# A change to a kernel

A Trainium2 kernel in Tile. Each change is traced through the code before it is run; then its result is given, and at the end why.

## The inputs

From the reference program:

~~~python
D_MODEL = 2048
BATCH = 1
SEQ = 512
DEPTH = 2
MIX_WIDTH = D_MODEL
EPS = 1e-6
BLOCK = 128
NEG = -1e30
SWA_WIDTH = MIX_WIDTH // 2
SWA_HEAD_DIM = 64
SWA_Q_HEADS = SWA_WIDTH // SWA_HEAD_DIM
SWA_KV_HEADS = 2
SWA_GROUP = SWA_Q_HEADS // SWA_KV_HEADS
WINDOW = 128
MLA_WIDTH = MIX_WIDTH - SWA_WIDTH
MLA_V_DIM = 128
MLA_HEADS = MLA_WIDTH // MLA_V_DIM
MLA_NOPE_DIM = 128
MLA_ROPE_DIM = 64
MLA_QK_DIM = MLA_NOPE_DIM + MLA_ROPE_DIM
Q_LORA_RANK = 384
KV_LORA_RANK = 256
ROPE_THETA = 10000.0
A_Q = SWA_Q_HEADS * SWA_HEAD_DIM
A_KV = SWA_KV_HEADS * SWA_HEAD_DIM
A_GATE = SWA_WIDTH
B_GATE = MLA_WIDTH
IN_WIDTH = A_Q + 2 * A_KV + A_GATE + Q_LORA_RANK + KV_LORA_RANK + MLA_ROPE_DIM + B_GATE
kernel_name = "hybrid_swa_sink_alibi_mla_gated_trunk"
_drawn_inputs = setup_inputs
def setup_inputs(seed: int = 0) -> dict:
    key = jax.random.key(seed)
    ks = jax.random.split(key, 11)
    f32 = jnp.float32
    x = jax.random.normal(ks[0], (BATCH, SEQ, D_MODEL), f32)
    attn_norm_g = 1.0 + 0.02 * jax.random.normal(ks[1], (DEPTH, D_MODEL), f32)
    w_in = jax.random.normal(ks[2], (DEPTH, D_MODEL, IN_WIDTH), f32) * D_MODEL ** -0.5
    swa_sinks = 0.5 * jax.random.normal(ks[3], (DEPTH, SWA_Q_HEADS), f32)
    q_a_norm_g = 1.0 + 0.02 * jax.random.normal(ks[4], (DEPTH, Q_LORA_RANK), f32)
    kv_a_norm_g = 1.0 + 0.02 * jax.random.normal(ks[5], (DEPTH, KV_LORA_RANK), f32)
    w_q_b = jax.random.normal(ks[6], (DEPTH, Q_LORA_RANK, MLA_HEADS * MLA_QK_DIM), f32) * Q_LORA_RANK ** -0.5
    w_kv_b = jax.random.normal(ks[7], (DEPTH, KV_LORA_RANK, MLA_HEADS * (MLA_NOPE_DIM + MLA_V_DIM)), f32) * KV_LORA_RANK ** -0.5
    w_out = jax.random.normal(ks[8], (DEPTH, MIX_WIDTH, D_MODEL), f32) * MIX_WIDTH ** -0.5
    final_norm_g = 1.0 + 0.02 * jax.random.normal(ks[9], (D_MODEL,), f32)
    return {"x": x, "attn_norm_g": attn_norm_g, "w_in": w_in, "swa_sinks": swa_sinks,
            "q_a_norm_g": q_a_norm_g, "kv_a_norm_g": kv_a_norm_g, "w_q_b": w_q_b,
            "w_kv_b": w_kv_b, "w_out": w_out, "final_norm_g": final_norm_g}
def setup_inputs(seed=0):
    import zlib
    import numpy as np
    out = dict(_drawn_inputs(seed))
    spreads = {}
    factors = {'attn_norm_g': 7.417,
     'swa_sinks': 11.348,
     'q_a_norm_g': 8.0,
     'kv_a_norm_g': 8.0,
     'final_norm_g': 7.753}
    for name, (base, spread) in spreads.items():
        noise = np.random.default_rng([zlib.crc32(name.encode()), seed]).standard_normal(out[name].shape)
        drawn = base * np.exp(spread * noise) if base else spread * noise
        out[name] = __import__('jax').numpy.asarray(drawn.astype(out[name].dtype))
    for name, factor in factors.items():
        out[name] = (out[name] * factor).astype(out[name].dtype)
    return out
~~~

## The kernel

This version passes the check below. Parts that the changes do not touch are left out, as marked.

~~~python
from contextlib import ExitStack
import numpy as np
import concourse.bass as bass
import concourse.tile as tile
from concourse import mybir
from concourse.masks import make_identity
from concourse._compat import with_exitstack
F32 = mybir.dt.float32
F32R = mybir.dt.float32r
I32 = mybir.dt.int32
AF = mybir.ActivationFunctionType
ALU = mybir.AluOpType
P = 128
D = 2048
S = 512
L = 2
NB = S // P
KT = D // P
EPS = 1e-6
NEG = -1e30
SWA_H = 16
SWA_D = 64
MLA_H = 8
QLR = 384
KVLR = 256
ROPE = 64
MLA_SCALE = 192 ** -0.5
SLOPES = [2.0 ** (-8.0 * (h + 1) / SWA_H) for h in range(SWA_H)]
NBLK = 83
WBUF = 4
RBUF = 3
AHEAD = 3
SAHEAD = 6
LAG = 14
TDMA = 3
NWARM = 3
RLEAD = 9
RSTEPS = (8, 3)
BLOCKS = {1: (0, 0), 2: (1, 0), 3: (1, 1)}
SUMS = {5: 0, 6: 1, 7: 2, 4: 3}
STAGE = {1: "A", 7: "A", 5: "B", 6: "B", 2: "D", 4: "D", 3: "C"}
FILLS = ([3, 6, 8, 8, 8, 8, 2, 2, 1, 4], [2, 4, 6, 9, 8, 7, 1, 4, 1, 4])
@with_exitstack
def trunk_kernel(ctx: ExitStack, tc, xT, x, g_in, w_lr, w_in, sinks, g_q, g_kv, w_qn, w_qr, w_kv, w_out, g_fin,
                 cos, sin, dist, tri, cmask, qscale, islope, out):
    nc = tc.nc
    const = ctx.enter_context(tc.tile_pool(name="const", bufs=1))
    blkp = ctx.enter_context(tc.tile_pool(name="blkp", bufs=NBLK))
    wp = ctx.enter_context(tc.tile_pool(name="wp", bufs=WBUF))
    small = ctx.enter_context(tc.tile_pool(name="small", bufs=6))
    rp = ctx.enter_context(tc.tile_pool(name="rp", bufs=1))
    dram = ctx.enter_context(tc.tile_pool(name="dram", bufs=1, space=bass.MemoryType.DRAM))
    psum = ctx.enter_context(tc.tile_pool(name="psum", bufs=8, space=bass.MemoryType.PSUM))
    def blk(dt=F32):
        return blkp.tile([P, S], dt, tag="blk", name="blk")
    def bank():
        return psum.tile([P, S], F32, tag="ps", name="ps")
    def sm4(n=NB):
        return small.tile([P, 8], F32, tag="sm", name="sm", bufs=32)[:, :n]
    def load_const(src, shape, name, eng=None):
        t = const.tile(shape, F32, name=name)
        (eng or nc.gpsimd).dma_start(t, src)
        return t
    g_in_sb = load_const(g_in, [P, L, KT], "g_in_sb", nc.sync)
    ident = const.tile([P, P], F32, name="ident")
    make_identity(nc, ident)
    ones = const.tile([P, P], F32, name="ones")
    nc.vector.memset(ones, 1.0)
    ones_r = const.tile([P, P], F32R, name="ones_r")
    nc.vector.tensor_copy(ones_r, ones)
    warm = const.tile([P, 1], F32, name="warm")
    nc.scalar.activation(warm, ones[:, 0:1], AF.Tanh)
    wsrc = blk()
    nc.vector.memset(wsrc, 0.0)
    wps = bank()
    for _ in range(NWARM):
        nc.tensor.matmul(wps, lhsT=ones, rhs=wsrc, start=True, stop=True)
    g_q_sb = load_const(g_q, [P, L, 3], "g_q_sb")
    g_kv_sb = load_const(g_kv, [P, L, 2], "g_kv_sb")
# ... lines 80 to 87 left out
    sdiv_sb = const.tile([P, L, SWA_H], F32, name="sdiv_sb")
    nc.vector.tensor_tensor(out=sdiv_sb, in0=sink_sb.rearrange("p (l h) -> p l h", l=L),
                            in1=isl_sb[:, None, :].broadcast_to([P, L, SWA_H]), op=ALU.mult)
    x_scr = dram.tile([S, D], F32, name="x_scr")
    t_scr = [dram.tile([4, 2, 4, P, 1024], F32, name=f"t_scr{l}") for l in range(L)]
    def split(src, hi, lo):
        nc.scalar.copy(hi, src)
        nc.vector.tensor_tensor(out=lo, in0=src, in1=hi.bitcast(F32), op=ALU.subtract)
    def split_scaled(src, g, hi, lo):
        nc.scalar.activation(hi, src, AF.Copy, scale=g)
        nc.vector.scalar_tensor_tensor(out=lo, in0=src, scalar=g, in1=hi.bitcast(F32), op0=ALU.mult, op1=ALU.subtract)
    def mm3(ps, lh, ll, rh, rl, first, last):
        nc.tensor.matmul(ps, lhsT=lh, rhs=rh, start=first, stop=False)
        nc.tensor.matmul(ps, lhsT=lh, rhs=rl, start=False, stop=False)
        nc.tensor.matmul(ps, lhsT=ll, rhs=rh, start=False, stop=last)
    def load_weight(src, n):
        raw = blk()
        nc.sync.dma_start(raw[:, :n], src)
        return raw, n
    def split_weight(rn):
        raw, n = rn
        hi, lo = blk(F32R), blk(F32R)
        split(raw[:, :n], hi[:, :n], lo[:, :n])
        return hi, lo
    def rsqrt(v, n):
        hx = sm4(n)
        nc.vector.tensor_scalar(out=hx, in0=v, scalar1=-0.5, scalar2=None, op0=ALU.mult)
        sh = small.tile([P, 8], I32, tag="shi", name="shi", bufs=2)[:, :n]
# ... lines 116 to 126 left out
    def token_sums(ps, col, accs, t0=0, n=NB):
        for tb in range(n):
            for i, a in enumerate(accs):
                nc.tensor.matmul(ps[:, col + tb:col + tb + 1], lhsT=a[:, (t0 + tb) * P:(t0 + tb + 1) * P], rhs=ones[:, 0:1],
                                 start=i == 0, stop=i == len(accs) - 1)
    def spread(r, n=NB):
        rh = small.tile([P, NB], F32R, tag="rh", name="rh", bufs=2)[:, :n]
# ... lines 134 to 144 left out
    def square_into(acc, src, first):
        if first:
            nc.scalar.activation(acc, src, AF.Square)
        else:
            sq = blk()[:, :src.shape[1]]
            nc.scalar.activation(sq, src, AF.Square)
            nc.gpsimd.tensor_tensor(out=acc, in0=acc, in1=sq, op=ALU.add)
    def mean_rsqrt(accs, t0=0, n=NB):
        ps = bank()
        token_sums(ps, 0, accs, t0, n)
        v = sm4(n)
        nc.vector.tensor_scalar(out=v, in0=ps[:, :n], scalar1=1.0 / D, scalar2=EPS, op0=ALU.mult, op1=ALU.add)
        return rsqrt(v, n)
    def root_rsqrt(v, n):
        t, y, a, b, y2, hx = (sm4(n) for _ in range(6))
        nc.scalar.activation(t, v, AF.Sqrt)
        nc.vector.tensor_scalar(out=hx, in0=v, scalar1=-0.5, scalar2=None, op0=ALU.mult)
        nc.vector.reciprocal(y, t)
        nc.vector.tensor_tensor(out=a, in0=y, in1=y, op=ALU.mult)
        nc.vector.tensor_tensor(out=b, in0=a, in1=hx, op=ALU.mult)
        nc.vector.scalar_tensor_tensor(out=y2, in0=b, scalar=1.5, in1=y, op0=ALU.add, op1=ALU.mult)
        return y2
    class Piece:
        def __init__(self, src, c, tile_):
            self.src, self.c, self.t = src, c, tile_
            self.hl = None
        def load(self):
            o = (self.c % 2) * 512
            if o == 0:
                raw = wp.tile([P, 1024], F32, tag="wraw", name="wraw", bufs=RBUF)
                nc.sync.dma_start(raw, self.src[self.c // 2])
                self.t.raw = raw
            else:
                raw = self.t.raw
            hi = wp.tile([P, 512], F32R, tag="whi", name="whi")
            lo = wp.tile([P, 512], F32R, tag="wlo", name="wlo")
            split(raw[:, o:o + 512], hi, lo)
            self.hl = (hi, lo)
        def ready(self):
            return all(self.t.acts[self.c * 4 + j] is not None for j in range(4))
        def step(self, j):
            kt = self.c * 4 + j
            hi, lo = self.hl
            s = slice(j * P, (j + 1) * P)
            a = self.t.acts[kt]
            if kt == 0:
                self.t.ps = bank()
            mm3(self.t.ps, hi[:, s], lo[:, s], a[0], a[1], kt == 0, kt == KT - 1)
            if kt == KT - 1:
                self.t.fin(self.t.ps)
        n = 4
        ahead = AHEAD
    class Dense:
        def __init__(self, acts, fin):
            self.acts, self.fin = acts, fin
        def pieces(self, src):
            return [Piece(src, c, self) for c in range(4)]
    class Low:
        n = 1
        ahead = AHEAD
        def __init__(self, l, kt, st, first, last):
            self.l, self.kt, self.st, self.first, self.last = l, kt, st, first, last
        def load(self):
            raw = wp.tile([P, 1024], F32, tag="wraw", name="wraw", bufs=RBUF)
            nc.sync.dma_start(raw[:, :704], w_lr[self.l, self.kt])
            hi, lo, hb, lb = (wp.tile([P, 512], F32R, tag=t, name=t) for t in ("whi", "wlo", "whi", "wlo"))
            split(raw[:, 0:512], hi, lo)
            nc.scalar.copy(hb[:, 0:192], raw[:, 512:704])
            nc.vector.tensor_tensor(out=lb[:, 0:128], in0=raw[:, 512:640], in1=hb[:, 0:128].bitcast(F32), op=ALU.subtract)
            nc.vector.tensor_tensor(out=hb[:, 192:256], in0=raw[:, 640:704], in1=hb[:, 128:192].bitcast(F32), op=ALU.subtract)
            self.hl = (hi, lo, hb, lb)
        def ready(self):
            return self.st["acts"][self.kt] is not None
        def step(self, j):
            st, kt = self.st, self.kt
            if self.first:
                st["ps"] = [bank() for _ in range(6)]
            hi, lo, hb, lb = self.hl
            ah, al = st["acts"][kt]
            ps = st["ps"]
            for i in range(4):
                s = slice(i * P, (i + 1) * P)
                mm3(ps[i], hi[:, s], lo[:, s], ah, al, self.first, self.last)
            mm3(ps[4], hb[:, :P], lb[:, :P], ah, al, self.first, self.last)
            nc.tensor.matmul(ps[5], lhsT=hb[:, P:2 * P], rhs=ah, start=self.first, stop=False)
            nc.tensor.matmul(ps[5], lhsT=hb[:, P:2 * P], rhs=al, start=False, stop=self.last)
    class Prod:
        n = 2
        ahead = SAHEAD
        def __init__(self, st, g, q, k, first, last, toks=(0, 1)):
            self.st, self.g, self.q, self.k, self.first, self.last, self.toks = st, g, q, k, first, last, toks
            self.n = len(toks)
            self.mate = None
            self.pair = False
            self.keep = False
        def src(self):
            st, g, kk = self.st, self.g, self.k // 2
            if self.q in BLOCKS:
                a, b = BLOCKS[self.q]
                return w_out[st.l, a, b, g, kk]
            return t_scr[st.l][SUMS[self.q], g, kk]
        def load(self):
            need(self.st, STAGE[self.q], self.k)
            o = (self.k % 2) * 512
            if self.mate is not None:
                raw = self.mate.raw
            else:
                raw = wp.tile([P, 1024], F32, tag="wraw", name="wraw", bufs=RBUF)
                if self.pair:
                    nc.sync.dma_start(raw, self.src())
                    self.raw = raw
                else:
                    nc.sync.dma_start(raw[:, o:o + 512], self.src()[:, o:o + 512])
            if self.keep or self.k % 2:
                hi, lo = blk(F32R), blk(F32R)
            else:
                hi = wp.tile([P, 512], F32R, tag="whi", name="whi")
                lo = wp.tile([P, 512], F32R, tag="wlo", name="wlo")
            split(raw[:, o:o + 512], hi, lo)
            self.hl = (hi, lo)
        def ready(self):
            return (self.q, self.k) in self.st.S
        def step(self, j):
            st, s = self.st, self.toks[j]
            new = self.first and self.q != 3
            if new:
                st.acc_ps[self.q, self.g, s] = bank()
            ps = st.acc_ps[5 if self.q == 3 else self.q, self.g, s]
            sh, sl = st.S[self.q, self.k]
            t = slice(s * P, (s + 1) * P)
            hi, lo = self.hl
            kw = dict(skip_group_check=True)
            nc.tensor.matmul(ps, lhsT=sh[:, t], rhs=hi, start=new, stop=False, **kw)
            nc.tensor.matmul(ps, lhsT=sh[:, t], rhs=lo, start=False, stop=False, **kw)
            nc.tensor.matmul(ps, lhsT=sl[:, t], rhs=hi, start=False, stop=self.last, **kw)
            if self.last:
                prod_fin(st, self.g, self.q, s)
    class Trans:
        n = 1
        ahead = AHEAD
        def __init__(self, st, kt):
            self.st, self.kt = st, kt
        def load(self):
            pass
        def ready(self):
            while late and not all((t, self.kt // 4) in self.st.xt for t in range(NB)):
                late.pop(0)[1]()
            return True
        def step(self, j):
            st, kt = self.st, self.kt
            c = (kt % 4) * P
            ps = bank()
            for t in range(NB):
                nc.tensor.transpose(ps[:, t * P:(t + 1) * P], st.xt[t, kt // 4][:, c:c + P], identity=ident)
            hi, lo = blk(F32R), blk(F32R)
            split_scaled(ps, g_in_sb[:, st.l, kt:kt + 1], hi, lo)
            st.acts[kt] = (hi, lo)
    stream = []
    pos = {"i": 0, "j": 0, "loaded": 0, "n": 0}
    late, tlist = [], [[] for _ in range(L)]
    def later(fn, lag=LAG):
        late.append((pos["n"] + lag, fn))
    def run_late(all_=False):
        while late and (all_ or late[0][0] <= pos["n"]):
            late.pop(0)[1]()
    def sums_after(l, t, n=TDMA):
        if tlist[l]:
            g = small.tile([P, 1], F32, tag="gate", name="gate", bufs=2)
            nc.gpsimd.tensor_tensor(out=g, in0=t[:, 0:1], in1=t[:, 0:1], op=ALU.add)
        for _ in range(min(n, len(tlist[l]))):
            tlist[l].pop(0)()
    def plan_sums(l):
        def cp(dst, src):
            tlist[l].append(lambda: nc.gpsimd.dma_start(dst, src))
        def add(dst, src):
            tlist[l].append(lambda: nc.gpsimd.dma_start(dst, src, accum_op=ALU.add, max_dma_last_dim=1024))
        t, b = t_scr[l], w_out[l]
        for g in range(2):
            for kk in range(4):
                cp(t[0, g, kk], b[0, 0, g, kk])
                cp(t[2, g, kk], b[0, 1, g, kk])
                add(t[0, g, kk], b[0, 1, g, kk])
                add(t[2, g, kk], b[1, 1, g, kk])
                cp(t[1, g, kk], t[0, g, kk])
                add(t[1, g, kk], b[1, 1, g, kk])
                cp(t[3, g, kk], t[1, g, kk])
                add(t[3, g, kk], b[1, 0, g, kk])
    def prefetch(upto):
        while pos["loaded"] < min(upto, len(stream)):
            stream[pos["loaded"]].load()
            pos["loaded"] += 1
    def fill(n):
        while n > 0 and pos["i"] < len(stream):
            it = stream[pos["i"]]
            if pos["j"] == 0:
                prefetch(pos["i"] + 1 + it.ahead)
            if not it.ready():
                return
            it.step(pos["j"])
            n -= 1
            pos["n"] += 1
            run_late()
            pos["j"] += 1
            if pos["j"] == it.n:
                pos["j"] = 0
                pos["i"] += 1
    def drain_to(index):
        while pos["i"] < index:
            before = (pos["i"], pos["j"])
            fill(1)
            assert (pos["i"], pos["j"]) != before
    class Layer:
        pass
    def new_layer(l):
        st = Layer()
        st.l = l
        st.acts = [None] * KT
        st.low = {"acts": st.acts}
        st.ys, st.s12, st.S, st.want, st.done = {}, {}, {}, [], set()
        st.acc_ps, st.a, st.u, st.v, st.xt, st.ot, st.xv = {}, {}, {}, {}, {}, {}, {}
        st.q, st.ga, st.gb, st.w = {}, {}, {}, {}
        return st
    layers = [new_layer(l) for l in range(L)]
    def kv_fin(st, which):
        def fin(ps):
            t = blk()
            nc.vector.tensor_tensor(out=t, in0=ps, in1=st.R, op=ALU.mult)
            st.kv[which] = t
            sums_after(st.l, t)
        return fin
    def q_fin(st, p):
        def fin(ps):
            qt = blk()
            nc.vector.scalar_tensor_tensor(out=qt, in0=ps, scalar=qsc_sb[:, p:p + 1], in1=st.R, op0=ALU.mult, op1=ALU.mult)
            r = []
            for e in range(2):
                t = blk(F32R)
                o, x_ = e * 64, (1 - e) * 64
                nc.scalar.copy(t[o:o + 64], qt[o:o + 64])
                nc.vector.tensor_tensor(out=t[x_:x_ + 64], in0=qt[o:o + 64], in1=t[o:o + 64].bitcast(F32), op=ALU.subtract)
                r.append(t)
            st.q[p] = r
            sums_after(st.l, qt)
        return fin
    def gate_fin(st, d, i):
        def fin(ps):
            gz = blk()
            nc.vector.scalar_tensor_tensor(out=gz, in0=ps, scalar=0.5, in1=st.R, op0=ALU.mult, op1=ALU.mult)
            gt = blk()
            nc.scalar.activation(gt, gz, AF.Tanh)
            nc.vector.scalar_tensor_tensor(out=gt, in0=gt, scalar=1.0, in1=gz, op0=ALU.add, op1=ALU.mult)
            d[i] = gt
            sums_after(st.l, gt)
        return fin
    H = 256
    def need(st, stage, k):
        if (stage, k) not in st.done and (stage, k) not in st.want:
            st.want.append((stage, k))
            build(st)
    def build(st):
        for key in list(st.want):
            stage, k = key
            y0, y1 = st.ys.get(2 * k), st.ys.get(2 * k + 1)
            if stage == "A" and y0 is not None:
                hi, lo = blk(F32R), blk(F32R)
                split(y0, hi, lo)
                st.S[1, k] = (hi[:, :H], lo[:, :H])
                st.S[7, k] = (hi[:, H:], lo[:, H:])
            elif stage == "B" and y0 is not None and y1 is not None:
                s = blk()
                nc.vector.scalar_tensor_tensor(out=s[:, H:], in0=y0[:, H:], scalar=-1.0, in1=y1[:, H:],
                                               op0=ALU.mult, op1=ALU.subtract)
                nc.vector.tensor_tensor(out=s[:, :H], in0=s[:, H:], in1=y0[:, :H], op=ALU.add)
                hi, lo = blk(F32R), blk(F32R)
                split(s, hi, lo)
                st.s12[k] = s
                st.S[5, k] = (hi[:, :H], lo[:, :H])
                st.S[6, k] = (hi[:, H:], lo[:, H:])
            elif stage == "D" and y1 is not None:
                hi, lo = blk(F32R), blk(F32R)
                split(y1, hi, lo)
                st.S[2, k] = (hi[:, :H], lo[:, :H])
                st.S[4, k] = (hi[:, H:], lo[:, H:])
            elif stage == "C" and k in st.s12:
                s = st.s12[k]
                nc.vector.tensor_tensor(out=s[:, H:], in0=s[:, H:], in1=y1[:, :H], op=ALU.add)
                hl = blk(F32R)
                split(s[:, H:], hl[:, :H], hl[:, H:])
                st.S[3, k] = (hl[:, :H], hl[:, H:])
            else:
                continue
            st.want.remove(key)
            st.done.add(key)
    def put_y(st, j, y):
        if j % 2 == 0:
            nc.vector.tensor_tensor(out=y[:, H:], in0=y[:, :H], in1=y[:, H:], op=ALU.subtract)
        st.ys[j] = y
        build(st)
    def prod_fin(st, g, q, s):
        ps = st.acc_ps[q, g, s] if q != 3 else st.acc_ps[5, g, s]
        key = g, s
        if q in (1, 7):
            t = blk()
            nc.scalar.copy(t, ps)
            (st.a if q == 1 else st.v)[key] = t
        elif q == 6:
            u, v, c = blk(), st.v[key], blk()
            nc.vector.tensor_tensor(out=u, in0=ps, in1=st.a[key], op=ALU.add)
            nc.vector.tensor_tensor(out=v, in0=u, in1=v, op=ALU.add)
            nc.vector.tensor_tensor(out=c, in0=st.acc_ps[5, g, s], in1=v, op=ALU.subtract)
            st.u[key] = u
            emit(st, 2 + s, 2 + g, c)
            if g == 1 and st.l == L - 1:
                nc.vector.tensor_tensor(out=u, in0=u, in1=st.xv.pop(s), op=ALU.subtract)
        elif q == 2:
            a = st.a.pop(key)
            nc.vector.tensor_tensor(out=a, in0=ps, in1=a, op=ALU.add)
            emit(st, s, g, a)
        elif q == 4:
            v = st.v.pop(key)
            nc.vector.tensor_tensor(out=v, in0=ps, in1=v, op=ALU.add)
            emit(st, 2 + s, g, v)
        elif q == 3:
            u = st.u.pop(key)
            nc.vector.tensor_tensor(out=u, in0=ps, in1=u, op=ALU.subtract)
            emit(st, s, 2 + g, u)
    def xsrc(st, t, f):
        return (x if st.l == 0 else x_scr)[t * P:(t + 1) * P, f * S:(f + 1) * S]
    def emit(st, t, f, c):
        l = st.l
        if not st.ot:
            st.ss = small.tile([P, 4 * NB], F32, tag="ss", name="ss", bufs=2)
        st.ot[t, f] = None
        last = l == L - 1 and f == 3 and t < 2
        if not last:
            nc.gpsimd.dma_start(c, xsrc(st, t, f), accum_op=ALU.add)
        def rest():
            sq = blk()
            nc.scalar.activation(sq, c, AF.Square, accum_out=st.ss[:, t * 4 + f:t * 4 + f + 1])
            if l < L - 1:
                nc.sync.dma_start(x_scr[t * P:(t + 1) * P, f * S:(f + 1) * S], c)
                layers[l + 1].xt[t, f] = c
                return
            if t == 1 and not last:
                nc.vector.tensor_tensor(out=c, in0=c, in1=st.gf[f], op=ALU.mult)
            st.ot[t, f] = c
            if all(st.ot.get((t, i)) is not None for i in range(4)):
                finish(st, t)
        if last:
            rest()
        else:
            later(rest)
    def finish(st, t):
# ... lines 498 to 503 left out
        for f in (3, 0, 1, 2):
            c = st.ot[t, f]
            if f == 3 or t != 1:
                nc.vector.scalar_tensor_tensor(out=c, in0=c, scalar=r, in1=st.gf[f], op0=ALU.mult, op1=ALU.mult)
            elif f > 0:
                nc.scalar.activation(c, c, AF.Copy, scale=r)
            else:
                nc.vector.tensor_scalar(out=c, in0=c, scalar1=r, scalar2=None, op0=ALU.mult)
            (nc.scalar if t == 1 and f in (1, 2) else nc.sync).dma_start(out[t * P:(t + 1) * P, f * S:(f + 1) * S], c)
    def out_items(st):
        def seq(g, q, ks, **kw):
            return [Prod(st, g, q, k, k == 0, k == 7, **kw) for k in ks]
        r = seq(0, 1, range(7)) + seq(1, 1, range(7)) + seq(0, 1, [7]) + seq(1, 1, [7])
        for q in (7, 5, 6, 2, 4):
            for g in range(2):
                r += seq(g, q, range(8))
        tail = seq(0, 3, range(8))
        if st.l < L - 1:
            tail += seq(1, 3, range(8))
            for n, kt in enumerate(range(8)):
                tail.insert(len(tail) - 8 + n, Trans(layers[st.l + 1], kt))
        else:
            h0, h1 = (seq(1, 3, range(8), toks=(s,)) for s in range(2))
            for a, b in zip(h0, h1):
                a.keep = True
                b.load = (lambda a=a, b=b: setattr(b, "hl", a.hl))
            link(h0)
            tail += h0 + h1
        r += tail
        link([a for a in r if isinstance(a, Prod) and len(a.toks) == 2])
        return r
    def link(items):
        for a, b in zip(items, items[1:]):
            if (a.g, a.q) == (b.g, b.q) and a.k % 2 == 0 and b.k == a.k + 1:
                a.pair, b.mate = True, a
    marks = {}
    for l in range(L):
        st = layers[l]
        for kt in range(KT):
            if l > 0 and kt < 8:
                stream.append(Trans(st, kt + 8))
            stream.append(Low(l, kt, st.low, kt == 0, kt == KT - 1))
        marks[l, "low"] = len(stream)
        plan_sums(l)
        st.kv = {}
        for which, t in (("k", 8), ("v", 9)):
            stream += Dense(st.acts, kv_fin(st, which)).pieces(w_in[l, t])
            marks[l, which] = len(stream)
        order = [("q", 0)]
        for i in range(8):
            if i < 7:
                order.append(("q", i + 1))
            order += [("ga", i), ("gb", i)]
        for kind, i in order:
            fin = q_fin(st, i) if kind == "q" else gate_fin(st, getattr(st, kind), i)
            t = {"q": i, "ga": 10 + i, "gb": 18 + i}[kind]
            stream += Dense(st.acts, fin).pieces(w_in[l, t])
            marks[l, kind, i] = len(stream)
        stream += out_items(st)
        marks[l, "out"] = len(stream)
    def low_rank(st):
        l = st.l
        ps = st.low["ps"]
        craw, accs = [], []
        for i in range(5):
            c = blk()
            nc.vector.tensor_copy(c, ps[i])
            craw.append(c)
            if i in (0, 3):
                a = blk()
                accs.append(a)
                nc.scalar.activation(a, ps[i], AF.Square)
            else:
                square_into(accs[-1], ps[i], False)
        krp = ps[5]
        kra, krb = blk(), blk()
# ... lines 580 to 596 left out
        for a, (idx, gs) in enumerate(((range(3), g_q_sb), (range(3, 5), g_kv_sb))):
            fp = spread(f8r[:, a * NB:(a + 1) * NB])
            for n, i in enumerate(idx):
                c = craw[i]
                nc.vector.scalar_tensor_tensor(out=c, in0=c, scalar=gs[:, l, n:n + 1], in1=fp, op0=ALU.mult, op1=ALU.mult)
                hi, lo = blk(F32R), blk(F32R)
                split(c, hi, lo)
                chat.append((hi, lo))
        st.qhat, st.kvhat = chat[:3], chat[3:]
        nc.vector.tensor_tensor(out=kra[0:64], in0=kra[0:64], in1=st.R[0:64], op=ALU.mult)
# ... lines 607 to 618 left out
        st.kr = (krh, krl, kr0)
    def swa_kv(st):
        kt_sb = st.kv["k"]
        st.KH, st.KL = [], []
        for g in range(2):
# ... lines 624 to 627 left out
            for o in (0, 64):
                nc.vector.tensor_tensor(out=kl[o:o + 64], in0=src, in1=kh[g * 64:g * 64 + 64].bitcast(F32), op=ALU.subtract)
            st.KH.append(kh)
            st.KL.append(kl)
        st.K0 = blk(F32R)
        for g in range(2):
            for i, k in enumerate((st.KH[g], st.KL[g])):
                nc.scalar.copy(st.K0[:, g * 256 + i * P:g * 256 + (i + 1) * P], k[:, :P].bitcast(F32))
    def swa_v(st):
# ... lines 637 to 640 left out
        VS = []
        for hb in range(2):
            vs = blk(F32R)
            vv = vs.rearrange("p (b c) -> p b c", c=P)
            src = vps[:, hb * 256:(hb + 1) * 256].rearrange("p (b c) -> p b c", c=64)
            split(src, vv[:, :, 0:64], vv[:, :, 64:128])
            VS.append(vv)
        st.VS = VS
    def swa_scores(st, p, e):
        l, g, h = st.l, p // 4, 2 * p + e
        q = st.q[p][e]
        mx = sm4()
        pr = [blk(), blk()]
        pv = []
        for hb in range(2):
            sp = bank()
            todo = []
            for q2 in range(2):
                qb = hb * 2 + q2
                n = 128 if qb == 0 else 256
                off = 0 if q2 == 0 else (128 if hb == 0 else 256)
                k0 = 0 if qb == 0 else (qb - 1) * P
                o = sp[:, q2 * 256:(q2 + 1) * 256]
                ql = q[:, qb * P:(qb + 1) * P]
                if qb == 0:
                    nc.tensor.matmul(o, lhsT=ql, rhs=st.K0[:, g * 256:(g + 1) * 256], start=True, stop=True)
                    todo.append((qb, n, o, pr[hb][:, off:off + n]))
                    continue
                nc.tensor.matmul(o, lhsT=ql, rhs=st.KH[g][:, k0:k0 + n], start=True, stop=False)
                nc.tensor.matmul(o, lhsT=ql, rhs=st.KL[g][:, k0:k0 + n], start=False, stop=True)
                todo.append((qb, n, o, pr[hb][:, off:off + n]))
            for qb, n, o, pt in todo:
                bias = dist_sb[:, 256 - n:]
                if qb == 0:
                    nc.vector.tensor_tensor(out=pt, in0=o[:, :P], in1=bias, op=ALU.add)
                    o, bias = o[:, P:], pt
                nc.vector.tensor_tensor_reduce(out=pt, in0=o, in1=bias, scale=1.0,
                                               scalar=sdiv_sb[:, l, h:h + 1], op0=ALU.add, op1=ALU.max,
                                               accum_out=mx[:, qb:qb + 1])
                pv.append(pt)
        return pv, mx, pr
    def swa_softmax(st, p, e, pm):
        l, h = st.l, 2 * p + e
        pv, mx, pr = pm
        nb, sm, es, rc = (sm4() for _ in range(4))
        nc.vector.tensor_scalar(out=nb, in0=mx, scalar1=-SLOPES[h], scalar2=None, op0=ALU.mult)
        for qb in range(NB):
            nc.scalar.activation(pv[qb], pv[qb], AF.Exp, bias=nb[:, qb:qb + 1], scale=SLOPES[h],
                                 accum_out=sm[:, qb:qb + 1])
        nc.scalar.activation(es, nb, AF.Exp, bias=sink_sb[:, l * SWA_H + h:l * SWA_H + h + 1])
        nc.vector.tensor_tensor(out=sm, in0=sm, in1=es, op=ALU.add)
        nc.vector.reciprocal(rc, sm)
        c = blk()
        nc.vector.tensor_tensor(out=c[:, P:2 * P], in0=pv[1][:, :P], in1=pv[1][:, P:], op=ALU.add)
        both = pr[1].rearrange("p (q h c) -> p q h c", h=2, c=P)
        nc.vector.tensor_tensor(out=c[:, 2 * P:].rearrange("p (q c) -> p q c", c=P), in0=both[:, :, 0, :],
                                in1=both[:, :, 1, :], op=ALU.add)
        nc.scalar.activation(c[:, :P], pv[0], AF.Copy, scale=rc[:, 0:1])
        c3 = c[:, P:].rearrange("p (q c) -> p q c", c=P)
        nc.vector.tensor_tensor(out=c3, in0=c3, in1=rc[:, 1:, None].broadcast_to([P, 3, P]), op=ALU.mult)
        return c
# ... lines 702 to 736 left out
    def mla_weights(st, h):
        l, hp = st.l, h // 2
        raw = {}
        if h % 2 == 0:
            raw["qr"] = load_weight(w_qr[l, hp], 384)
        raw["qn"] = load_weight(w_qn[l, h], 384)
        if h % 2 == 0:
            raw["k"] = load_weight(w_kv[l, 0, hp], 512)
            raw["v"] = load_weight(w_kv[l, 1, hp], 512)
        for n, rn in raw.items():
            yield
            st.w[n] = split_weight(rn)
# ... lines 749 to 760 left out
        st.qrs = []
# ... lines 762 to 777 left out
        hi, lo = blk(F32R), blk(F32R)
        split(ps, hi, lo)
        st.vtok.append((hi, lo))
    def mla_q(st):
        nh, nl = st.w["qn"]
        ps = bank()
        for k in range(3):
            c = slice(k * P, (k + 1) * P)
            mm3(ps, nh[:, c], nl[:, c], st.qhat[k][0], st.qhat[k][1], k == 0, k == 2)
        qh, ql = blk(F32R), blk(F32R)
        split(ps, qh, ql)
        return qh, ql
    def mla_k(st, e):
        kw = st.w["k"]
        ps = bank()
        for k in range(2):
            c = slice(k * 256 + e * P, k * 256 + (e + 1) * P)
            mm3(ps, kw[0][:, c], kw[1][:, c], st.kvhat[k][0], st.kvhat[k][1], k == 0, k == 1)
        kh, kl = blk(F32R), blk(F32R)
        split(ps, kh, kl)
        k0 = blk(F32R)
        split(ps[:, :P], k0[:, :P], k0[:, P:2 * P])
        return kh, kl, k0
# ... lines 801 to 813 left out
    def mla_scores(st, h, qk, e):
        qh, ql, kh, kl, k0 = qk
        krh, krl, kr0 = st.kr
        qr = st.qrs[e]
        mx = sm4()
        pa, pb, pc = blk(), blk(), blk()
        pv = [pa[:, :128], pb[:, :256], pa[:, 128:512], pc]
        for qb in range(NB):
            n = (qb + 1) * P
            c = slice(qb * P, (qb + 1) * P)
            if qb == 0:
                o = bank()[:, :2 * P]
                nc.tensor.matmul(o, lhsT=qh[:, c], rhs=k0[:, :2 * P], start=True, stop=False)
                nc.tensor.matmul(o, lhsT=qr[:, c], rhs=kr0[:, :2 * P], start=False, stop=False)
                nc.tensor.matmul(o[:, :P], lhsT=ql[:, c], rhs=k0[:, :P], start=False, stop=True)
                nc.vector.tensor_tensor(out=pv[0], in0=o[:, :P], in1=cmask_sb[:, S - P:], op=ALU.add)
                nc.vector.tensor_tensor_reduce(out=pv[0], in0=o[:, P:], in1=pv[0], scale=1.0, scalar=-3e38,
                                               op0=ALU.add, op1=ALU.max, accum_out=mx[:, 0:1])
                continue
            o = bank()[:, :n]
            mm3(o, qh[:, c], ql[:, c], kh[:, :n], kl[:, :n], True, False)
            nc.tensor.matmul(o, lhsT=qr[:, c], rhs=krh[:, :n], start=False, stop=False)
            nc.tensor.matmul(o, lhsT=qr[:, c], rhs=krl[:, :n], start=False, stop=True)
            nc.vector.tensor_tensor_reduce(out=pv[qb], in0=o, in1=cmask_sb[:, S - n:], scale=1.0, scalar=-3e38,
                                           op0=ALU.add, op1=ALU.max, accum_out=mx[:, qb:qb + 1])
        return pv, mx
    def mla_softmax(pm):
        pv, mx = pm
        nb, sm, rc = (sm4() for _ in range(3))
        nc.vector.tensor_scalar(out=nb, in0=mx, scalar1=-MLA_SCALE, scalar2=None, op0=ALU.mult)
        for qb in range(NB):
            nc.scalar.activation(pv[qb], pv[qb], AF.Exp, bias=nb[:, qb:qb + 1], scale=MLA_SCALE,
                                 accum_out=sm[:, qb:qb + 1])
        nc.vector.reciprocal(rc, sm)
        for qb in range(NB):
            if qb % 2:
                nc.scalar.activation(pv[qb], pv[qb], AF.Copy, scale=rc[:, qb:qb + 1])
            else:
                nc.vector.tensor_scalar(out=pv[qb], in0=pv[qb], scalar1=rc[:, qb:qb + 1], scalar2=None, op0=ALU.mult)
        return pv
    def mla_transpose(pv):
        r = {}
        for bank_ in ((0,), (1, 3), (2,)):
# ... lines 857 to 859 left out
            for kb in bank_:
                for qb in range(kb, NB):
                    nc.tensor.transpose(tp[:, off + (qb - kb) * P:off + (qb - kb + 1) * P],
                                        pv[qb][:, kb * P:(kb + 1) * P], identity=ident)
                spans.append((kb, off, (NB - kb) * P))
                off += (NB - kb) * P
            th, tl = blk(F32R), blk(F32R)
            split(tp[:, :off], th[:, :off], tl[:, :off])
            for kb, o_, w in spans:
                r[kb] = (th[:, o_:o_ + w], tl[:, o_:o_ + w])
        return r
    def mla_av(st, h, vtok, pt):
        e = h % 2
        av = bank()
        for n, kb in enumerate((0, 1, 3, 2)):
            vh_, vl_ = vtok[kb // 2]
            c = slice((kb % 2) * 256 + e * P, (kb % 2) * 256 + (e + 1) * P)
            mm3(av[:, kb * P:], vh_[:, c], vl_[:, c], pt[kb][0], pt[kb][1], n == 0, n == 3)
        return av
    def gated(av, gt):
        y = blk()
        nc.vector.tensor_tensor(out=y, in0=av, in1=gt, op=ALU.mult)
        return y
    layers[0].acc = blk()
    def load_x(kt):
        xt = blk()
        nc.sync.dma_start(xt, xT[:, kt, :])
        hi, lo = blk(F32R), blk(F32R)
        split_scaled(xt, g_in_sb[:, 0, kt:kt + 1], hi, lo)
        square_into(layers[0].acc, xt, kt == 0)
        layers[0].acts[kt] = (hi, lo)
    for kt in range(KT):
        load_x(kt)
        if kt < 2:
            prefetch(kt + 1)
        elif kt % 2:
            drain_to(kt // 2)
    for l in range(L):
        st = layers[l]
        def residual_rms():
            if l == 0:
                r = mean_rsqrt([st.acc])
            else:
                s = layers[l - 1].ss.rearrange("p (t f) -> p t f", f=4)
                s2, s1, v = sm4(8), sm4(), sm4()
# ... lines 905 to 911 left out
            st.R = rp.tile([P, S], F32, tag="R", name="R")
# ... lines 913 to 916 left out
        if l > 0:
            drain_to(marks[l, "low"] - RLEAD)
            residual_rms()
        drain_to(marks[l, "low"])
        lr = low_rank(st)
        wg = mla_weights(st, 0)
        next(lr)
        if l == 0:
            fill(4)
            residual_rms()
        drain_to(marks[l, "k"])
        swa_kv(st)
        next(wg)
        fill(4)
        next(lr)
        drain_to(marks[l, "v"])
        next(wg)
        fill(4)
# ... lines 935 to 937 left out
        next(wg)
        fill(3)
        next(wg)
        fill(3)
        next(wg, None)
        drain_to(marks[l, "q", 0])
        fill(4)
        qk = mla_proj(st, 0, 3)
        fill(2)
        for i in range(8):
            e2 = i % 2
            F = FILLS[e2]
            wg = mla_weights(st, i + 1) if i < 7 else iter(())
            next(wg, None)
            pm0 = swa_scores(st, i, 0)
            fill(F[0])
            pm1 = swa_scores(st, i, 1)
            c0 = swa_softmax(st, i, 0, pm0)
            fill(F[1])
            c1 = swa_softmax(st, i, 1, pm1)
            mpm = mla_scores(st, i, qk, e2)
            vtok = st.vtok
            fill(F[2])
            mla_softmax(mpm)
            pt = [swa_transpose((c0, c1), 0)]
            fill(F[3])
            pt.append(swa_transpose((c0, c1), 1))
            fill(F[4])
            next(wg, None)
            yt = blk()
            swa_av(st, i, 0, pt, yt)
            fill(F[5])
            next(wg, None)
            swa_av(st, i, 1, pt, yt)
            drain_to(marks[l, "ga", i])
            y = blk()
            nc.vector.tensor_tensor(out=y, in0=yt, in1=st.ga.pop(i), op=ALU.mult)
            put_y(st, 2 * i, y)
            fill(F[6])
            next(wg, None)
            mpt = mla_transpose(mpm[0])
            fill(F[7])
            next(wg, None)
# ... lines 981 to 983 left out
            av = mla_av(st, i, vtok, mpt)
            drain_to(marks[l, "gb", i])
            put_y(st, 2 * i + 1, gated(av, st.gb.pop(i)))
            st.q.pop(i)
        if l == L - 1:
            st.gf = []
            for f in range(4):
                t = blk()
                nc.sync.dma_start(t, g_fin[f * S:(f + 1) * S].rearrange("(o c) -> o c", o=1).broadcast_to([P, S]))
                st.gf.append(t)
            for s in range(2):
                t = blk()
                nc.sync.dma_start(t, xsrc(st, s, 3))
                st.xv[s] = t
        drain_to(marks[l, "out"])
        if l == L - 1:
            run_late(True)
def _constants():
    f = np.float32
# ... lines 1003 to 1023 left out
    def tiles(w):
        n = w.shape[2] // P
        return c(w.reshape(L, 2, 8, P, n, P).transpose(0, 4, 1, 3, 2, 5).reshape(L, n, 2, P, 8 * P))
# ... lines 1027 to 1047 left out
def kernel(**inputs):
    import concourse.bacc as bacc
    from concourse.bass_utils import run_bass_kernel_spmd
    arrays = _layout(**{k: np.asarray(v) for k, v in inputs.items()})
    arrays.update(_constants())
    nc = bacc.Bacc("TRN2", target_bir_lowering=False, num_devices=1)
    feed, args = {}, []
    for name, a in arrays.items():
        feed[f"in_{name}"] = a
        args.append(nc.dram_tensor(f"in_{name}", a.shape, mybir.dt.from_np(a.dtype), kind="ExternalInput").ap())
    out = nc.dram_tensor("out_x", (S, D), F32, kind="ExternalOutput").ap()
    with tile.TileContext(nc) as tc:
        trunk_kernel(tc, *args, out)
    r = run_bass_kernel_spmd(nc, [feed], core_ids=[0])
# ... lines 1062 to 1064 left out
~~~

## The check

Each version is built for the chip and then run in the instruction-level simulator with its race detector on. The run must end, and the outputs must be finite and agree with the reference within bounds. A version can fail by a data race, a semaphore race, a deadlock, NaN or inf, wrong values, a read of memory that it has not written, or a refusal by the build. The simulator fills memory that was never written with NaN and refuses most reads of bytes that still belong to an earlier tile. Tile gives a tile its slot at its first write; tiles of one tag take their slots in the order in which the code first writes them, while other ready work may be reordered; a deadlock over slots is found when the kernel is built.

## Change 1, to the kernel above

~~~diff
--- before.py
+++ after.py
@@ -32,7 +32,8 @@
 AHEAD = 3
 SAHEAD = 6
 LAG = 14
-TDMA = 3
+FETCH = (0, 6)
+TDMA = (3, 3, 4)
 NWARM = 3
 RLEAD = 9
 RSTEPS = (8, 3)
@@ -234,8 +235,6 @@
         def __init__(self, st, g, q, k, first, last, toks=(0, 1)):
             self.st, self.g, self.q, self.k, self.first, self.last, self.toks = st, g, q, k, first, last, toks
             self.n = len(toks)
-            self.mate = None
-            self.pair = False
             self.keep = False
         def src(self):
             st, g, kk = self.st, self.g, self.k // 2
@@ -243,24 +242,19 @@
                 a, b = BLOCKS[self.q]
                 return w_out[st.l, a, b, g, kk]
             return t_scr[st.l][SUMS[self.q], g, kk]
+        def fetch(self):
+            o = (self.k % 2) * 512
+            self.raw = blk()
+            nc.sync.dma_start(self.raw, self.src()[:, o:o + 512])
         def load(self):
             need(self.st, STAGE[self.q], self.k)
-            o = (self.k % 2) * 512
-            if self.mate is not None:
-                raw = self.mate.raw
-            else:
-                raw = wp.tile([P, 1024], F32, tag="wraw", name="wraw", bufs=RBUF)
-                if self.pair:
-                    nc.sync.dma_start(raw, self.src())
-                    self.raw = raw
-                else:
-                    nc.sync.dma_start(raw[:, o:o + 512], self.src()[:, o:o + 512])
+            raw = self.raw
             if self.keep or self.k % 2:
                 hi, lo = blk(F32R), blk(F32R)
             else:
                 hi = wp.tile([P, 512], F32R, tag="whi", name="whi")
                 lo = wp.tile([P, 512], F32R, tag="wlo", name="wlo")
-            split(raw[:, o:o + 512], hi, lo)
+            split(raw, hi, lo)
             self.hl = (hi, lo)
         def ready(self):
             return (self.q, self.k) in self.st.S
@@ -299,20 +293,20 @@
             hi, lo = blk(F32R), blk(F32R)
             split_scaled(ps, g_in_sb[:, st.l, kt:kt + 1], hi, lo)
             st.acts[kt] = (hi, lo)
-    stream = []
-    pos = {"i": 0, "j": 0, "loaded": 0, "n": 0}
+    stream, marks = [], {}
+    pos = {"i": 0, "j": 0, "loaded": 0, "fetched": 0, "n": 0}
     late, tlist = [], [[] for _ in range(L)]
     def later(fn, lag=LAG):
         late.append((pos["n"] + lag, fn))
     def run_late(all_=False):
         while late and (all_ or late[0][0] <= pos["n"]):
             late.pop(0)[1]()
-    def sums_after(l, t, n=TDMA):
+    def sums_after(l, t, n):
         if tlist[l]:
             g = small.tile([P, 1], F32, tag="gate", name="gate", bufs=2)
-            nc.gpsimd.tensor_tensor(out=g, in0=t[:, 0:1], in1=t[:, 0:1], op=ALU.add)
+            tc.keep_in_program_order(nc.gpsimd.tensor_tensor(out=g, in0=t[:, 0:1], in1=t[:, 0:1], op=ALU.add))
         for _ in range(min(n, len(tlist[l]))):
-            tlist[l].pop(0)()
+            tc.keep_in_program_order(tlist[l].pop(0)())
     def plan_sums(l):
         def cp(dst, src):
             tlist[l].append(lambda: nc.gpsimd.dma_start(dst, src))
@@ -320,16 +314,30 @@
             tlist[l].append(lambda: nc.gpsimd.dma_start(dst, src, accum_op=ALU.add, max_dma_last_dim=1024))
         t, b = t_scr[l], w_out[l]
         for g in range(2):
-            for kk in range(4):
-                cp(t[0, g, kk], b[0, 0, g, kk])
-                cp(t[2, g, kk], b[0, 1, g, kk])
-                add(t[0, g, kk], b[0, 1, g, kk])
-                add(t[2, g, kk], b[1, 1, g, kk])
-                cp(t[1, g, kk], t[0, g, kk])
-                add(t[1, g, kk], b[1, 1, g, kk])
-                cp(t[3, g, kk], t[1, g, kk])
-                add(t[3, g, kk], b[1, 0, g, kk])
+            for k2 in range(2):
+                two = [(g, k2 * 2 + i) for i in range(2)]
+                for c in two:
+                    cp(t[(2, *c)], b[(0, 1, *c)])
+                    cp(t[(0, *c)], b[(0, 0, *c)])
+                for c in two:
+                    add(t[(2, *c)], b[(1, 1, *c)])
+                    add(t[(0, *c)], b[(0, 1, *c)])
+                for c in two:
+                    cp(t[(1, *c)], t[(0, *c)])
+                for c in two:
+                    add(t[(1, *c)], b[(1, 1, *c)])
+                for c in two:
+                    cp(t[(3, *c)], t[(1, *c)])
+                for c in two:
+                    add(t[(3, *c)], b[(1, 0, *c)])
     def prefetch(upto):
+        l = 0 if pos["i"] < marks.get((0, "out"), 1 << 30) else L - 1
+        ahead = FETCH[pos["i"] >= marks.get((l, "gb", 7), 1 << 30)]
+        while pos["fetched"] < min(upto + ahead, len(stream)):
+            it = stream[pos["fetched"]]
+            if isinstance(it, Prod):
+                it.fetch()
+            pos["fetched"] += 1
         while pos["loaded"] < min(upto, len(stream)):
             stream[pos["loaded"]].load()
             pos["loaded"] += 1
@@ -370,7 +378,6 @@
             t = blk()
             nc.vector.tensor_tensor(out=t, in0=ps, in1=st.R, op=ALU.mult)
             st.kv[which] = t
-            sums_after(st.l, t)
         return fin
     def q_fin(st, p):
         def fin(ps):
@@ -384,7 +391,6 @@
                 nc.vector.tensor_tensor(out=t[x_:x_ + 64], in0=qt[o:o + 64], in1=t[o:o + 64].bitcast(F32), op=ALU.subtract)
                 r.append(t)
             st.q[p] = r
-            sums_after(st.l, qt)
         return fin
     def gate_fin(st, d, i):
         def fin(ps):
@@ -394,11 +400,15 @@
             nc.scalar.activation(gt, gz, AF.Tanh)
             nc.vector.scalar_tensor_tensor(out=gt, in0=gt, scalar=1.0, in1=gz, op0=ALU.add, op1=ALU.mult)
             d[i] = gt
-            sums_after(st.l, gt)
         return fin
     H = 256
     def need(st, stage, k):
         if (stage, k) not in st.done and (stage, k) not in st.want:
+            if stage in ("B", "C"):
+                for i in (k, k + 1):
+                    if i < 8 and (stage + "0", i) not in st.done and (stage + "0", i) not in st.want:
+                        st.want.append((stage + "0", i))
+                        build(st)
             st.want.append((stage, k))
             build(st)
     def build(st):
@@ -410,14 +420,15 @@
                 split(y0, hi, lo)
                 st.S[1, k] = (hi[:, :H], lo[:, :H])
                 st.S[7, k] = (hi[:, H:], lo[:, H:])
-            elif stage == "B" and y0 is not None and y1 is not None:
+            elif stage == "B0" and y0 is not None and y1 is not None:
                 s = blk()
                 nc.vector.scalar_tensor_tensor(out=s[:, H:], in0=y0[:, H:], scalar=-1.0, in1=y1[:, H:],
                                                op0=ALU.mult, op1=ALU.subtract)
                 nc.vector.tensor_tensor(out=s[:, :H], in0=s[:, H:], in1=y0[:, :H], op=ALU.add)
+                st.s12[k] = s
+            elif stage == "B" and ("B0", k) in st.done:
                 hi, lo = blk(F32R), blk(F32R)
-                split(s, hi, lo)
-                st.s12[k] = s
+                split(st.s12[k], hi, lo)
                 st.S[5, k] = (hi[:, :H], lo[:, :H])
                 st.S[6, k] = (hi[:, H:], lo[:, H:])
             elif stage == "D" and y1 is not None:
@@ -425,9 +436,11 @@
                 split(y1, hi, lo)
                 st.S[2, k] = (hi[:, :H], lo[:, :H])
                 st.S[4, k] = (hi[:, H:], lo[:, H:])
-            elif stage == "C" and k in st.s12:
+            elif stage == "C0" and ("B", k) in st.done:
                 s = st.s12[k]
                 nc.vector.tensor_tensor(out=s[:, H:], in0=s[:, H:], in1=y1[:, :H], op=ALU.add)
+            elif stage == "C" and ("C0", k) in st.done:
+                s = st.s12[k]
                 hl = blk(F32R)
                 split(s[:, H:], hl[:, :H], hl[:, H:])
                 st.S[3, k] = (hl[:, :H], hl[:, H:])
@@ -447,6 +460,8 @@
             t = blk()
             nc.scalar.copy(t, ps)
             (st.a if q == 1 else st.v)[key] = t
+        elif q == 5 and st.l == L - 1 and key == (0, 0):
+            tc.keep_in_program_order(nc.scalar.activation(warm, ones[:, 0:1], AF.Sqrt))
         elif q == 6:
             u, v, c = blk(), st.v[key], blk()
             nc.vector.tensor_tensor(out=u, in0=ps, in1=st.a[key], op=ALU.add)
@@ -527,16 +542,10 @@
             for a, b in zip(h0, h1):
                 a.keep = True
                 b.load = (lambda a=a, b=b: setattr(b, "hl", a.hl))
-            link(h0)
+                b.fetch = lambda: None
             tail += h0 + h1
         r += tail
-        link([a for a in r if isinstance(a, Prod) and len(a.toks) == 2])
         return r
-    def link(items):
-        for a, b in zip(items, items[1:]):
-            if (a.g, a.q) == (b.g, b.q) and a.k % 2 == 0 and b.k == a.k + 1:
-                a.pair, b.mate = True, a
-    marks = {}
     for l in range(L):
         st = layers[l]
         for kt in range(KT):
@@ -950,12 +959,15 @@
             wg = mla_weights(st, i + 1) if i < 7 else iter(())
             next(wg, None)
             pm0 = swa_scores(st, i, 0)
+            sums_after(l, pm0[1], TDMA[0])
             fill(F[0])
             pm1 = swa_scores(st, i, 1)
+            sums_after(l, pm1[1], TDMA[1])
             c0 = swa_softmax(st, i, 0, pm0)
             fill(F[1])
             c1 = swa_softmax(st, i, 1, pm1)
             mpm = mla_scores(st, i, qk, e2)
+            sums_after(l, mpm[1], TDMA[2])
             vtok = st.vtok
             fill(F[2])
             mla_softmax(mpm)
~~~

### Trace

1. Hunks in order.
 - `FETCH = (0, 6)` is new and `TDMA` becomes a tuple of three.
 - `Prod` loses `mate` and `pair`; a new `fetch` loads one [128, 512] half into a `blk` tile, and `load` splits that instead of a `wraw` half.
 - `marks` moves up; `pos` gains `fetched`; `sums_after` takes an explicit `n` and wraps its instructions in `tc.keep_in_program_order`.
 - `plan_sums` interleaves two chunks.
 - `prefetch` runs a fetch pointer ahead of the load pointer.
 - The three `fin` functions lose `sums_after`; the main loop calls it on `mx` tiles.
 - Stages B and C split into B0/B and C0/C.
 - `prod_fin` adds a Sqrt into `warm` for q 5 in the last layer.
 - `link` goes; `h1` items get an empty `fetch`.

2. Names. `marks` is filled in the `for l in range(L)` block before the first `prefetch` call, which is in the `load_x` loop. `marks.get((0, "out"), 1 << 30)` therefore finds a real value. No printed use of the old scalar `TDMA` remains: `sums_after` has no default and all three calls pass `TDMA[0]`, `TDMA[1]`, `TDMA[2]`. `link` has no remaining caller.

3. Is `self.raw` always set before `load` reads it? `fetched` advances to `min(upto + ahead, len(stream))` with `ahead` 0 or 6, before `loaded` advances to `upto`.
 - First trip: `upto` is 1, item 0 is a Low, nothing is fetched, and `fetched` is 1.
 - Middle: at the last Dense piece of layer 0, item.ahead is 3 and `upto` covers three Prods; each is fetched, then loaded.
 - Last: the bound is `len(stream)` for both pointers.
 An `h1` item has `b.fetch` empty and its `load` is replaced by the lambda that copies `a.hl`; the matching `h0` item is earlier in the stream, so `a.hl` exists. Closed by the order of the two while loops.

4. Shapes and contents. `self.src()` is [128, 1024] for both `w_out[st.l, a, b, g, kk]` and `t_scr[...]`; `[:, o:o + 512]` with o 0 or 512 fits the [128, 512] blk exactly. `split(raw, hi, lo)` reads all 512 columns, all written by the DMA. Old code read the same half. Nothing unwritten is read.

5. Could a fetch from `t_scr` be issued before its writers exist in the code? A read's tracked Tile dependency on its data arises only from writers already traced. `plan_sums` makes per (g, k2) 4+4+2+2+2+2 = 16 entries, over four pairs 64. The loop pops 3+3+4 = 10 per iteration: 60 after i = 5, and the last 4 in i = 6. The first `t_scr` reader is q = 5 at Prod offset 32 (16 items of q 1, 16 of q 7). A fetch reaches offset 32 when pos + 1 + 6 + 6 > 32, so pos is at least offset 20, past q 1 with k = 7. That item needs `("A", 7)`, hence `ys[14]`, put in i = 7. All 64 are traced by then. Closed by `return (self.q, self.k) in self.st.S`. The Trainium skill's DMA page says two DMAs on one queue are not ordered by it; here the accesses are to tiles, so Tile's tracked dependency supplies the completion wait.

6. Are the sums unchanged? t2 = b01 + b11; t0 = b00 + b01; t1 = copy of t0 after its add, + b11; t3 = copy of t1 after its add, + b10. In each pair the `for c in two` passes keep the chain order: cp, add, then cp of t1, add, cp of t3, add. Same values. Accumulates into one region are separated by the tracked write-write dependency; issue is on gpsimd, where the skill places accumulating DMA.

7. Gate operand. `pm0[1]` is `mx` from `return pv, mx, pr`; `mpm[1]` is `mx` from `return pv, mx`. Column 0 is written by `accum_out=mx[:, qb:qb + 1]` at qb = 0 in both. Both are SBUF, legal for gpsimd. `g` has no reader and two slots, as before. Does it lengthen `sm` lifetimes into a cycle? The gate waits only on earlier scores and earlier gpsimd work; those DMAs wait only on the gate and earlier gpsimd work. No edge runs to a later instruction.

8. Stages. `need(st, "B", 0)` puts B0 0 and B0 1, each followed by `build`, then B 0. B0 writes s: s[H:] = -y0[H:] - y1[H:], s[:H] = s[H:] + y0[:H], as before. B needs `("B0", k) in st.done`. At k = 7 only i = 7 is considered, by `i < 8`. Does an in-place C0 damage S[6]? C0 requires `("B", k) in st.done`, so the split reading s is traced first, and hi/lo are separate tiles; Tile orders the write after the reads. For C0 of k+1, every B has been requested by q = 5 loads, and q 3 loads come over 60 items later. If `ys[15]` is missing when B0 7 is asked, it stays in `want` and `put_y` calls `build`. `list(st.want)` is a copy, and B0 precedes B in it, so both can finish in one pass. y1 in C0 is `ys[2k+1]`, not altered by `put_y` (odd j skips the subtraction). Values are unchanged.

9. `warm` Sqrt: input `ones[:, 0:1]` is 1.0, output an existing [128, 1] const tile; finite and unread. The new `elif` tests q 5, which formerly matched no branch, so no later branch is masked.

10. Slots of tag `blk`: 83, not raised, while raws move in. The danger is a live set above 83 at some allocation, which the build can report as a deadlock. Before `marks[l, "gb", 7]` the fetch lead is 0: at most three Prods beyond the last Dense, each raw last read by its own `split` when loaded; `prefetch` fetches up to three before loading, so up to three extra. This first occurs in i = 6; by the scores of i = 7, qhat and kvhat (10 tiles) and the k weight pair are past their printed uses. Live there after the scores, roughly: acts 32, ys about 15, vtok 4, mla values 3 plus transposes 6, A splits and odd weights about 8, gates about 3, raws 3: about 74.

11. After gb 7 the acts have no later reader, freeing 32, and the lead of 6 begins. At q 7, g 1, item j: A 16-2j, B 2j, s j+1, ys 16-(j+1), a 4, v about 3, odd weights about 8, raws about 7 plus transients, gf 4 and xv 2 in layer 1: about 62. At q 6: B 16, s 8 and odd ys 8, a, v, u up to 12, weights 8, raws 7, D up to 14 replacing spent B, c 4, gf/xv 6: about 70. Around q 4: s 8, odd ys 8, D 16, output tiles up to 12, u and v up to 8, weights and raws 15, gf 6: about 73. Last tail of layer 1: C up to 8, s tiles shrinking, output tiles 16, kept weights 16, gf 4, raws 6: under 65. Layer 0's tail replaces kept weights with 16 new acts and 16 xt: similar. These are estimates, since some lines are unseen, but none crosses 83.

12. SBUF bytes: tags and bufs keep their sizes (`wraw` still [128, 1024] by 3), so no space growth. PSUM use is untouched.

13. Left-out lines: low_rank, mla_proj, finish and swa_transpose are partly or fully hidden, and no hunk alters them. `keep_in_program_order` is a builder call whose behaviour is not shown; it receives the returned instruction, and trace order is already consistent with all dependencies.

14. Weighing: no fault was followed to a failure. The riskiest new access is the early fetch of `t_scr`, closed by `ready` and the 64-entry count. The remaining risk is slot pressure of the blk tag, then the new builder call. The forecast is a pass.

Verdict before the run: it passes the check (chance of passing: 80 in 100).

### Result

The version passed the check. It also gave the right result on a Trainium2 chip.

## Why change 1 passed

A near version deadlocked:

~~~text
DeadlockException: Deadlock detected!
Tile blk_4772 (needed by I-4775, InstTensorCopy from kernel.py::95) is waiting for a slot of tag 'blk' (without tag= or offset=, a tile's tag is its name) of pool 'blkp' (bufs=83); all of that tag's slots are held by blk_1038, blk_1041, blk_1068, blk_1069, blk_1073, blk_1074, blk_1078, blk_1079, blk_1094, blk_1095, blk_1099, blk_1100, blk_1109, blk_1110, blk_1115, blk_122, blk_123, blk_140, blk_141, blk_160, blk_161, blk_169, blk_170, blk_1731, blk_1846, blk_2217, blk_223, blk_224, blk_232, blk_233, blk_2421, blk_269, blk_270, blk_278, blk_279, blk_2801, blk_2916, blk_315, blk_316, blk_324, bl [cut]
[cut]
~~~

From that version to this one:

~~~diff
--- before.py
+++ after.py
@@ -33,5 +33,5 @@
 SAHEAD = 6
 LAG = 14
-FETCH = 12
+FETCH = (0, 6)
 TDMA = (3, 3, 4)
 NWARM = 3
@@ -294,5 +294,5 @@
             split_scaled(ps, g_in_sb[:, st.l, kt:kt + 1], hi, lo)
             st.acts[kt] = (hi, lo)
-    stream = []
+    stream, marks = [], {}
     pos = {"i": 0, "j": 0, "loaded": 0, "fetched": 0, "n": 0}
     late, tlist = [], [[] for _ in range(L)]
@@ -332,5 +332,7 @@
                     add(t[(3, *c)], b[(1, 0, *c)])
     def prefetch(upto):
-        while pos["fetched"] < min(upto + FETCH, len(stream)):
+        l = 0 if pos["i"] < marks.get((0, "out"), 1 << 30) else L - 1
+        ahead = FETCH[pos["i"] >= marks.get((l, "gb", 7), 1 << 30)]
+        while pos["fetched"] < min(upto + ahead, len(stream)):
             it = stream[pos["fetched"]]
             if isinstance(it, Prod):
@@ -545,5 +547,4 @@
         r += tail
         return r
-    marks = {}
     for l in range(L):
         st = layers[l]
~~~

The easiest break was the 83 slots of tag `blk`. Change 1 moves the Prod weight loads out of `wraw` (three slots) into `blk` tiles, through `self.raw = blk()`. A tile fetched early holds its slot until its own `split`.

The protecting line is `ahead = FETCH[pos["i"] >= marks.get((l, "gb", 7), 1 << 30)]` with `FETCH = (0, 6)`. No extra lead exists while Dense pieces still read the 32 `acts` tiles. The lead of 6 starts at the first Prod, when those readers are all behind it in program order.

The near version used `upto + FETCH` with 12 everywhere. With `AHEAD` 3, the fetch pointer reached Prods up to 15 items past the current Dense piece, so up to 12 raws waited unsplit beside the acts. Its message says all 83 slots are held while an InstTensorCopy, likely the `nc.scalar.copy(hi, src)` of `split`, needs one. Low-numbered pairs among the holders, such as blk_122 and blk_123, are likely acts; the cut list names no raw. The rule that a tile waits for a slot of its tag is in the message; that a deadlock over slots is found at build is in the text of the check. A margin for this version is not printed.

The trace in hindsight. Step 10 decided it: "the fetch lead is 0" before gb 7 is the line that separates the two versions. The last step instead ranked the `t_scr` fetch as riskiest, though slots were.

Step 10 is false in "`prefetch` fetches up to three before loading": there `upto` grows by one per item, so one Prod is fetched, then loaded. Step 11 leaves out the jump at the first Prod: `upto + ahead` moves from offset 3 to 13, so ten raws are fetched before four loads.

The live totals in steps 10 and 11 are estimates resting on left-out lines; step 13 assumes what `keep_in_program_order` does. Step 5 is false in "The first `t_scr` reader is q = 5 at Prod offset 32": `SUMS` holds `7: 2`, so q 7 reads `t_scr` from offset 16, and `upto + ahead` passes that at offset 4, where `ready` has asked for no more than `("A", 3)`. Offset 20 and the closure by `ready`, repeated in step 14, therefore fall. The 64 entries come first because the lead starts only after gb 7, which by the printed fill counts is reached in i = 7, after the last pops in i = 6. Step 7 also misquotes `mla_scores`, which at qb 0 writes `accum_out=mx[:, 0:1]`; its conclusion stands. Recounted and sound: 16 entries a pair, 64 in all, ten pops an iteration. The pass settles the slot doubt and that builder call.

To carry over. When prefetched loads move into a shared pool tag whose slot count stays fixed, count the tiles fetched but not yet consumed at the point where the longest-lived tiles of that tag still have readers, and find the line that limits the lead there.
